# A change to a kernel

A Trainium2 kernel in raw Bass. Each change is traced through the code before it is run; then its result is given, and at the end why.

## The inputs

From the reference program:

~~~python
D_MODEL = 1024
BATCH = 1
SEQ = 128
DEPTH = 2
DEC_BATCH = 1
DEC_SEQ = 512
PAST_LEN = 128
GRID_W = 64
Q_BLOCK = 128
HEAD_DIM = 64
ROPE_BASE = 10000.0
EPS = 1e-6
NEG_INF = -1e30
A_HEADS = 4
A_QK = 32
A_V = 64
B_HEADS = 4
B_KV = 2
WINDOW = 128
C_HEADS = 4
C_KV = 2
D_HEADS = 4
D_Q_LORA = 256
D_KV_LORA = 128
D_NOPE = 64
D_ROPE = 32
D_V = 64
D_QK = D_NOPE + D_ROPE
N_BRANCH = 4
BRANCH_W = 256
PEER_HEADS = 8
PEER_KEYS = 128
PEER_EXPERTS = PEER_KEYS * PEER_KEYS
PEER_QDIM = 256
PEER_HALF = PEER_QDIM // 2
PEER_TOPK = 16
PEER_CHUNK = 128
IN_SIZES = (A_HEADS * 2 * A_QK, A_HEADS * 2 * A_QK, A_HEADS * A_V,
            B_HEADS * HEAD_DIM, B_KV * HEAD_DIM, B_KV * HEAD_DIM,
            C_HEADS * HEAD_DIM, C_KV * HEAD_DIM, C_KV * HEAD_DIM,
            D_Q_LORA, D_KV_LORA, D_ROPE, N_BRANCH * D_MODEL)
IN_COLS = sum(IN_SIZES)
kernel_name = 'hybrid_diffusion_prefix_trunk_step'
~~~

The reference program's inputs, by name, type and shape:

~~~text
x_prompt: float32 [1, 128, 1024]
x_sample: float32 [1, 512, 1024]
c: float32 [1, 1024]
cache_a_k: float32 [1, 2, 128, 4, 2, 32]
cache_a_v: float32 [1, 2, 128, 4, 64]
cache_b_k: float32 [1, 2, 128, 2, 64]
cache_b_v: float32 [1, 2, 128, 2, 64]
cache_c_k: float32 [1, 2, 128, 2, 64]
cache_c_v: float32 [1, 2, 128, 2, 64]
cache_d_ckv: float32 [1, 2, 128, 128]
cache_d_krope: float32 [1, 2, 128, 32]
c_ctx: float32 [1024]
ada_w: float32 [2, 1024, 6144]
ada_b: float32 [2, 6144]
norm1_g: float32 [2, 1024]
norm2_g: float32 [2, 1024]
w_in: float32 [2, 1024, 6304]
a_lam: float32 [2, 4, 32]
a_qk_g: float32 [2, 2, 32]
a_subln_g: float32 [2, 64]
b_sink: float32 [2, 4]
b_qk_g: float32 [2, 2, 64]
c_qk_g: float32 [2, 2, 64]
d_qnorm_g: float32 [2, 256]
d_kvnorm_g: float32 [2, 128]
w_d_qb: float32 [2, 256, 384]
w_d_kvb: float32 [2, 128, 512]
d_qk_g: float32 [2, 2, 96]
w_branch: float32 [2, 4, 256, 1024]
w_out: float32 [2, 1024, 1024]
peer_wq: float32 [2, 1024, 2048]
peer_subkeys: float32 [2, 8, 2, 128, 128]
peer_u: float32 [2, 16384, 1024]
peer_v: float32 [2, 16384, 1024]
~~~

## The kernel

This version passes the check below. Parts that the changes do not touch are left out, as marked.

~~~python
import math
from contextlib import ExitStack
import numpy as np
# ... lines 4 to 9 stand in the diff
AX = mybir.AxisListType
P = 128
D = 1024
DC = D // P
DEPTH = 2
LAT, CTX, PAST = 512, 128, 128
TOK = LAT + CTX
KEYS = LAT + PAST + CTX
NEWK = LAT + PAST
TILES = TOK // P
# ... lines 20 to 23 left out
A_QK, HD, D_QK, D_NOPE, D_ROPE = 32, 64, 96, 64, 32
HEADS = 4
SCALE = {"A": A_QK ** -0.5, "B": HD ** -0.5, "C": HD ** -0.5, "D": D_QK ** -0.5}
PH, PK, TOPK = 8, 128, 16
SUB = 2 * PH
E1 = PK
RING = 4
SLOT = 1280
N_ADA, N_FM, N_V, N_GATE, N_WOUT, N_WQ = 48, 14, 4, 32, 8, 16
B_FM = N_ADA
B_V = B_FM + N_FM
B_DQ = B_V + N_V
B_KV = B_DQ + 1
B_GATE = B_KV + 1
B_WOUT = B_GATE + N_GATE
B_WQ = B_WOUT + N_WOUT
# ... lines 40 to 45 stand in the diff
G_LAM, G_SINK, G_LINIT, G_LREST = 140, 268, 272, 273
G_ALL = 274
# ... lines 48 to 52 left out
class Arena:
    def __init__(self, tensor, start, size):
        self.tensor, self.at, self.end = tensor, start, size
    def take(self, *dims):
        n = int(np.prod(dims))
        ap = self.tensor[:, self.at:self.at + n]
        self.at += n
        assert self.at <= self.end, (self.at, self.end)
        if len(dims) == 2:
            ap = ap.rearrange("p (a b) -> p a b", a=dims[0])
        if len(dims) == 3:
            ap = ap.rearrange("p (a b c) -> p a b c", a=dims[0], b=dims[1])
        return ap
# ... lines 66 to 71 stand in the diff
    NI = len(items)
    ROPED = {"aq", "ak", "bq", "bk", "cq", "ck", "dq", "dk"}
    norm_no = {n: i for i, n in enumerate(n for n in range(NI) if items[n] not in (("qa", 0), ("kr", 0)))}
    rope_no = {n: i for i, n in enumerate(n for n in range(NI) if items[n][0] in ROPED)}
    NN, NR = len(norm_no), len(rope_no)
    at_item = {it: n for n, it in enumerate(items)}
    units = [(br, j, t, hh) for br in "ABCD" for j in range(2) for t in range(TILES) for hh in range(2)]
# ... lines 79 to 85 stand in the diff
        def sem(name):
# ... lines 87 to 92 stand in the diff
        MD = sb("MD", [P, 96])
# ... lines 94 to 101 stand in the diff
            return PF[0:parts, 512 * b:512 * b + n]
        ones, grp32, grp64 = (CN[:, c:c + P] for c in (C_ONES, C_G32, C_G64))
# ... lines 104 to 116 left out
        KT = a.take(5, KEYS)
        KR = a.take(KEYS)
        DK = a.take(HEADS, KEYS)
        QT = a.take(6, TOK)
        DQ = a.take(HEADS, TOK)
        QA = a.take(2, TOK)
        VT = a.take(KTILES, 512)
# ... lines 124 to 146 stand in the diff
        EW = p_.take(3, P)
        EWT = p_.take(3, P)
# ... lines 149 to 157 stand in the diff
        w_used = sem("weights_used")
        cs_ready, mod_copied, lam_sum, lam_exp = sem("cs_ready"), sem("mod_copied"), sem("lam_sum"), sem("lam_exp")
        cs_sig = sem("cs_sig")
        sq_ready, ss_ready, std_ready = sem("norm_squares"), sem("norm_sums"), sem("norm_std")
        pj_ready, y_ready, qs_ready, qstd_ready = sem("proj_ready"), sem("raw_ready"), sem("head_sums"), sem("head_std")
        yn_ready, rot_ready, t1_ready, rope_done = sem("normed"), sem("rotated"), sem("cos_part"), sem("rope_done")
        v_out = sem("v_out")
        st_out = sem("states_out")
        s_ready, nm_ready, exp_done, p_ready = sem("scores"), sem("neg_max"), sem("exp_done"), sem("probs")
        t_ready, pt_ready, pv_done, o_done = sem("probs_turned"), sem("probs_t_out"), sem("pv_done"), sem("heads_out")
        sub_sq, sub_ss, sub_std = sem("sub_squares"), sem("sub_sums"), sem("sub_std")
        g_ready, sg_ready, gm_free = sem("gate_ready"), sem("sigmoid_ready"), sem("gated")
        wo_done, q_done = sem("residual_added"), sem("peer_q_out")
        sc_ready, s_evac, cm_ready, ce_ready, tk_ready = (sem(n) for n in (
# ... lines 172 to 178 stand in the diff
        y_out = sem("y_out")
        idle_cells = iter(range(64))
        def settled(eng):
            n = next(idle_cells)
            cell = IDLE[:, n:n + 1]
            if eng.engine == nc.vector.engine:
                nc.vector.memset(cell, 0.0)
            elif eng.engine == nc.scalar.engine:
                nc.scalar.copy(cell, eps)
            elif eng.engine == nc.gpsimd.engine:
                nc.gpsimd.tensor_tensor(cell, eps, eps, ALU.mult)
            else:
                nc.tensor.matmul(bank(7)[:, 508:510], ident, iota[:, 0:2], start=True, stop=True)
        def phase_end(eng, l, n):
# ... lines 193 to 198 stand in the diff
        @block.sync
        def _(sp):
# ... lines 201 to 206 stand in the diff
            with sp.Fori(0, DEPTH) as l:
                sp.wait_ge(layer_free, l + 1)
                sp.dma_start(GN[:, :], vecs[l]).then_inc(l_in, 16)
                with sp.Fori(0, N_ADA // RING) as i:
                    for k in range(RING):
                        sp.wait_ge(w_used, l * BLOCKS + i * RING + (k + 1))
                        sp.dma_start(WR[:, k, 0:D], ada[l, i * RING + k]).then_inc(w_in[k], 16)
# ... lines 214 to 224 left out
                with sp.Fori(0, N_GATE // RING) as i:
                    for k in range(RING):
                        sp.wait_ge(w_used, l * BLOCKS + i * RING + (B_GATE + k + 1))
                        sp.dma_start(WR[:, k, 0:SLOT], wgate[l, i * RING + k]).then_inc(w_in[k], 16)
                for n in range(N_WOUT):
                    load(l, B_WOUT + n, WR[:, (B_WOUT + n) % RING, 0:D], wout[l, n])
                for n in range(N_WQ):
                    if n == RING:
                        sp.wait_ge(bar, l * (4 * NBAR) + 4 * 6)
# ... lines 234 to 257 stand in the diff
            sp.wait_ge(st_out, 48 * DEPTH)
        @block.tensor
# ... lines 260 to 266 stand in the diff
            for _ in range(2):
                pe.nop().then_inc(gmm_done, 1)
            def both(out, lhsT, rhs, start, stop, n=TOK):
                pe.matmul(out(0, 512), lhsT, rhs(0, 512), start=start, stop=stop)
# ... lines 271 to 276 stand in the diff
            def norm(l, which):
                for c in range(DC):
                    pe.wait_ge(sq_ready, l * (2 * DC) + (which * DC + c + 1))
                    last = both(cols(0), ones, lambda lo, hi: NSQ[:, c, lo:hi], c == 0, c == DC - 1)
                last.then_inc(ss_ready, 1)
            def project(l, n):
                kind, j = items[n]
                base = 1024 * (n % 2)
                if n >= 2:
                    pe.wait_ge(y_ready, l * NI + (n - 1))
                if kind == "dq":
# ... lines 288 to 291 left out
                    for kc in range(2):
                        lhsT = w[:, kc * HEADS * D_QK + j * D_QK:kc * HEADS * D_QK + (j + 1) * D_QK]
                        last = both(cols(base, D_QK), lhsT, lambda lo, hi: QA[:, kc, lo:hi], kc == 0, kc == 1)
                    last.then_inc(w_used if j == HEADS - 1 else pj_ready, 1)
                elif kind == "dk":
                    w = weights(l, B_KV)
# ... lines 298 to 306 stand in the diff
                if n not in norm_no:
                    return
                pe.wait_ge(y_ready, l * NI + (n + 1))
                if norm_no[n] >= 1:
                    pe.wait_ge(qstd_ready, l * NN + norm_no[n])
# ... lines 312 to 318 left out
            def rotate(l, n):
                if n not in rope_no:
                    return
                kind, _ = items[n]
                r = rope_no[n]
                pe.wait_ge(yn_ready, l * NN + (norm_no[n] + 1))
# ... lines 325 to 327 left out
                m = rot32 if kind[0] == "a" else rot96 if kind[0] == "d" else rot64
                pe.matmul(bank(6, LAT, parts), m, YN[0:parts, r % 2, :], start=True, stop=True).then_inc(rot_ready, 1)
# ... lines 330 to 341 stand in the diff
                w = weights(l, B_KV)
                for t in range(KTILES):
                    last = pe.matmul(PF[:, 256 * t:256 * t + 256], KT[:, 4, qcols(t)], w[:, HEADS * D_QK:HEADS * (D_QK + HD)],
                                     start=True, stop=True)
                last.then_inc(w_used, 1)
            def scores(l, u):
                br, j, t, hh = units[u]
                h = 2 * j + hh
                for g in maps_of[u]:
# ... lines 351 to 362 left out
                    at = 1024 * (g % 2)
                    for lo, hi in key_spans(br, t):
                        last = pe.matmul(PF[:, at:at + hi - lo], q, k[:, lo:hi], start=True, stop=True)
                        at += hi - lo
                    last.then_inc(s_ready, 1)
            def turn(l, u):
# ... lines 369 to 372 left out
                for i in range(len(key_tiles(br, t))):
                    last = pe.transpose(PF[:, 2048 + P * i:2048 + P * i + P], PB[:, u % 3, 0, P * i:P * i + P], ident)
                last.then_inc(t_ready, 1)
            def weigh(l, u):
# ... lines 377 to 387 left out
                for i, kt in enumerate(tiles):
                    last = pe.matmul(out, v(kt), PT[:, u % 2, P * i:P * i + P], start=i == 0, stop=i == len(tiles) - 1)
# ... lines 390 to 392 left out
            with pe.Fori(0, DEPTH) as l:
                norm(l, 0)
                with pe.Fori(0, N_ADA // RING) as i:
                    for k in range(RING):
# ... lines 397 to 399 left out
                        for c in range(DC):
                            last = pe.matmul(bank(7, 8)[:, 2 * k:2 * k + 2], WR[:, k, c * P:(c + 1) * P], CS[:, 2 * c:2 * c + 2],
# ... lines 402 to 426 left out
                for j in range(2):
                    pe.wait_ge(sub_sq, l * 2 + (j + 1))
                    both(cols(1024 * j), grp64, lambda lo, hi: HSQ[:, j, lo:hi], True, True).then_inc(sub_ss, 1)
                phase_end(pe, l, 3)
                with pe.Fori(0, DC) as i:
# ... lines 432 to 440 stand in the diff
                                        lambda lo, hi: OUT[:, 2 * k + e, lo:hi], e == 0, e == 1)
                        last.then_inc(w_used, 1)
                pe.wait_ge(gm_free, l * N_GATE + (N_GATE + 2))
                for n in range(N_WOUT):
                    w = weights(l, B_WOUT + n)
                    if n >= 2:
                        pe.wait_ge(wo_done, l * N_WOUT + (n - 1))
                    for c in range(DC):
                        last = both(cols(1024 * (n % 2)), w[:, c * P:(c + 1) * P], lambda lo, hi: YS[:, c, lo:hi],
                                    c == 0, c == DC - 1)
                    last.then_inc(w_used, 1)
                phase_end(pe, l, 4)
# ... lines 453 to 481 stand in the diff
                            pe.wait_ge(g_evac, l * (32 * TILES) + i * 2 + (32 * t + b + 1))
                            for k in range(4):
# ... lines 484 to 509 stand in the diff
                act.nop().then_inc(ge_done, 1)
                act.nop().then_inc(g_evac, 1)
            act.wait_ge(c_in, 32)
            nc.scalar.activation(SM[:, 144:160], CS[:, :], ACT.Sigmoid).then_inc(cs_sig, 1)
# ... lines 514 to 519 left out
            def used(l, n):
                act.wait_ge(w_used, l * BLOCKS + (RING + n + 1))
            def raw(l, n):
                kind, j = items[n]
                base = 1024 * (n % 2)
# ... lines 525 to 536 left out
                before = [m for m in norm_no if m <= n - 2]
# ... lines 538 to 542 left out
            def std(l, n):
                if n not in norm_no:
                    return
                kind, _ = items[n]
# ... lines 547 to 566 left out
            def turned(l, u):
# ... lines 568 to 572 left out
                nc.scalar.copy(PT[:, u % 2, 0:n], PF[:, 2048:2048 + n]).then_inc(pt_ready, 1)
            def heads(l, g):
# ... lines 575 to 587 stand in the diff
                    if s < NI:
                        raw(l, s)
# ... lines 590 to 595 stand in the diff
                act.dma_start(st_kr[l], KR[0:D_ROPE, NEWK:KEYS]).then_inc(st_out, 16)
                act.dma_start(st_v[l], VT[:, 5, :]).then_inc(st_out, 16)
# ... lines 598 to 607 left out
                for j in range(2):
                    act.wait_ge(sub_ss, l * 2 + (j + 1))
                    nc.scalar.activation(HSTD[:, j, :], PF[:, 1024 * j:1024 * j + TOK], ACT.Sqrt, bias=eps,
                                         scale=1.0 / HD).then_inc(sub_std, 1)
                act.wait_ge(st_out, l * 48 + 48)
                settled(act)
# ... lines 614 to 642 stand in the diff
                        for b in range(2):
                            act.wait_ge(gmm_done, l * (32 * TILES) + i * 2 + (32 * t + b + 3))
                            nc.scalar.copy(GB[:, :, bass.ds(i * 8 + 4 * b, 4)],
# ... lines 646 to 663 stand in the diff
                dve.nop().then_inc(ac_done, 1)
            dve.wait_ge(c_in, 32)
            dve.wait_ge(cs_sig, 1)
            nc.vector.tensor_tensor(CS[:, :], CS[:, :], SM[:, 144:160], ALU.mult).then_inc(cs_ready, 1)
            dve.wait_ge(x_in, 16)
            def norm(l, which):
                dve.wait_ge(std_ready, l * 2 + (which + 1))
                nc.vector.reciprocal(NRS, NSTD)
                dve.drain()
                for c in range(DC):
                    nc.vector.tensor_tensor(HT[:, c, :], XT[:, c, :], NRS, ALU.mult)
                dve.drain()
                for c in range(DC):
# ... lines 677 to 682 stand in the diff
                        "ckv": lambda: KT[:, 4, :], "qa": lambda: QA[:, j, :],
                        "dq": lambda: DQ[0:D_QK, j, :], "dk": lambda: DK[0:D_QK, j, :]}[kind]()
# ... lines 685 to 703 left out
            def rope(l, n):
# ... lines 705 to 710 left out
                dve.wait_ge(rot_ready, l * NR + (r + 1))
                nc.vector.tensor_tensor(T2[0:parts, :], bank(6, LAT, parts), TG[0:parts, 2 * tab + 1, :], ALU.mult)
# ... lines 713 to 718 stand in the diff
                    s = slice(g % 8, g % 8 + 1)
                    n = P * len(key_tiles(br, t))
                    at = 1024 * (g % 2)
# ... lines 722 to 773 left out
            with dve.Fori(0, DEPTH) as l:
# ... lines 775 to 827 left out
                for n in range(N_WOUT):
                    dve.wait_ge(w_used, l * BLOCKS + (RING + B_WOUT + n + 1))
                    for g, (lo, hi) in enumerate(((0, LAT), (LAT, TOK))):
                        last = nc.vector.scalar_tensor_tensor(XT[:, n, lo:hi], PF[:, 1024 * (n % 2) + lo:1024 * (n % 2) + hi],
                                                              MD4[:, 2, n, g:g + 1], XT[:, n, lo:hi], ALU.mult, ALU.add)
                    last.then_inc(wo_done, 1)
# ... lines 834 to 839 stand in the diff
                m1, m2 = (x.rearrange("p (h s k) -> p h s k", h=PH, s=TOPK) for x in (S1, S2))
                V4 = V1.rearrange("p (h s) k -> p h s k", s=2)
# ... lines 842 to 848 stand in the diff
                    nc.vector.tensor_tensor(m1, V4[:, :, 0, :].unsqueeze(3).broadcast_to(all4),
                                            V4[:, :, 1, :].unsqueeze(2).broadcast_to(all4), ALU.add)
                    dve.drain()
                    top16(lambda h: CV[:, h, :], lambda h: CIU[:, h, :], lambda h: c1[:, h, :], lambda h: c2[:, h, :], PH)
                    nc.vector.tensor_tensor(CM, CV, CV[:, :, 0:1].broadcast_to([P, PH, TOPK]), ALU.subtract).then_inc(cm_ready, 1)
# ... lines 854 to 877 left out
                    with dve.Fori(0, 16) as i:
                        for b in range(2):
                            dve.wait_ge(gmm_done, l * (32 * TILES) + i * 2 + (32 * t + b + 1))
                            for k in range(4):
                                tok = bass.ds(i * 8 + (4 * b + k), 1)
                                nc.vector.tensor_scalar(HOT[:, b, 2 * k, :], iota, EWT[:, 1, tok], None, ALU.is_equal)
# ... lines 884 to 901 stand in the diff
                for c in range(DC):
# ... lines 903 to 918 stand in the diff
                    if r >= 2:
# ... lines 920 to 927 stand in the diff
    if br == "B":
        return [(LAT, NEWK), (P * max(0, t - 1), P * min(4, t + 2))]
    return [(0, LAT), (LAT, NEWK)]
# ... lines 931 to 975 left out
def kernel(**inputs):
# ... lines 977 to 979 left out
    L = DEPTH
# ... lines 981 to 1032 left out
    uT = x["peer_u"].reshape(L, E1, P, DC, P).transpose(0, 1, 4, 3, 2).reshape(L, E1, P, D)
    vtab = x["peer_v"].reshape(L, E1, P, D)
# ... lines 1035 to 1058 left out
~~~

## The check

Each version is built for the chip and then run in the instruction-level simulator with its race detector on. The run must end, and the outputs must be finite and agree with the reference within bounds. A version can fail by a data race, a semaphore race, a deadlock, NaN or inf, wrong values, a read of memory that it has not written, or a refusal by the build. The simulator fills memory that was never written with NaN and refuses most reads of bytes that still belong to an earlier tile.

## Change 1, to the kernel above

~~~diff
--- before.py
+++ after.py
@@ -4,6 +4,7 @@
 import concourse.bass as bass
 from concourse import mybir
 F32 = mybir.dt.float32
+F32R = mybir.dt.float32r
 U32 = mybir.dt.uint32
 ALU = mybir.AluOpType
 ACT = mybir.ActivationFunctionType
@@ -40,6 +41,8 @@
 BLOCKS = B_WQ + N_WQ
 assert BLOCKS % RING == 0 and B_GATE % RING == 0
 PER_SLOT = BLOCKS // RING
+SPLIT_NO = {n: i for i, n in enumerate([*range(B_FM, B_DQ), *range(B_GATE, B_WOUT), *range(B_WQ, BLOCKS)])}
+N_SPLIT = len(SPLIT_NO)
 G_ADAB, G_N1, G_N2 = 0, 96, 112
 G_AQ, G_AK, G_BQ, G_BK, G_CQ, G_CK = range(128, 134)
 G_QA, G_CKV, G_DQ, G_DK, G_SUB = 134, 136, 137, 138, 139
@@ -66,6 +69,7 @@
 def build(nc, xT, csT, consts, trig, vecs, ada, wfm, wv, wdq, wkv, wgate, wout, wq, subk, uT, vtab,
           cache_k, cache_kr, cache_v, yT, st_k, st_kr, st_v):
     gates = nc.dram_tensor("gates_by_expert", (E1, P, TOK), F32, kind="Internal").ap()
+    sub_rows = nc.dram_tensor("sub_key_scores", (TILES, P, SUB * PK), F32, kind="Internal").ap()
     items = ([("aq", 0), ("aq", 1), ("ak", 0), ("ak", 1), ("bq", 0), ("bq", 1), ("bk", 0), ("cq", 0), ("cq", 1),
               ("ck", 0), ("qa", 0), ("qa", 1), ("ckv", 0), ("kr", 0)]
              + [("dq", h) for h in range(HEADS)] + [("dk", h) for h in range(HEADS)])
@@ -79,7 +83,7 @@
     maps = [(u, m) for u, x in enumerate(units) for m in range(2 if x[0] == "A" else 1)]
     maps_of = [[g for g, (uu, _) in enumerate(maps) if uu == u] for u in range(len(units))]
     NU, NM = len(units), len(maps)
-    NBAR = 8
+    NBAR = 9
     with ExitStack() as ctx:
         def sb(name, shape, dt=F32):
             return ctx.enter_context(nc.sbuf_tensor(name, shape, dt))
@@ -87,6 +91,8 @@
             return ctx.enter_context(nc.semaphore(name))
         XT = sb("XT", [P, DC, TOK])
         HT = sb("HT", [P, DC, TOK])
+        HR = sb("HR", [P, 2, DC, TOK], F32R)
+        UR = sb("UR", [P, 2, 2, D], F32R)
         WR = sb("WR", [P, RING, SLOT])
         CN = sb("CN", [P, C_ALL])
         GN = sb("GN", [P, G_ALL])
@@ -94,8 +100,13 @@
         CS = sb("CS", [P, 16])
         SM = sb("SM", [P, 160])
         IDLE = sb("IDLE", [P, 64])
-        AF = 37500
-        AR = sb("AR", [P, AF])
+        AF = 25300
+        with nc.sbuf_tensor("AR", [P, AF], F32) as AR:
+            pass
+        VR = sb("VR", [P, 4, 2, D], F32R)
+        HB = sb("HB", [P, 4, 2, TOK], F32R)
+        GT = sb("GT", [P, 4, TOK])
+        HW = sb("HW", [P, 4, TOK])
         PS = ctx.enter_context(nc.psum_tensor("PS", [P, 8, 512], F32))
         PF = PS[:, :, :].rearrange("p a b -> p (a b)")
         def bank(b, n=512, parts=P):
@@ -124,23 +135,27 @@
         VD = a.take(KTILES, 256)
         shared = a.at
         q_ = Arena(AR, shared, AF)
-        TG = q_.take(6, LAT)
+        HF = HT[:, :, :].rearrange("p a b -> p (a b)")
+        TG = HF[:, 0:6 * LAT].rearrange("p (a b) -> p a b", a=6)
+        SQX = HF[:, 6 * LAT:6 * LAT + TOK]
         YB, SQ, YN = q_.take(2, KEYS), q_.take(2, KEYS), q_.take(2, LAT)
-        STD, RST = q_.take(2, KEYS), q_.take(KEYS)
-        SQX, T1, T2 = q_.take(TOK), q_.take(2, LAT), q_.take(LAT)
+        RST = q_.take(KEYS)
+        STD = VD.rearrange("p a b -> p (a b)").rearrange("p (a b) -> p a b", a=2)
+        T1 = HF[:, 6 * LAT + TOK:8 * LAT + TOK].rearrange("p (a b) -> p a b", a=2)
+        T2 = RST[:, 0:LAT]
+        OUT = HT
         t_ = Arena(AR, shared, AF)
-        OUT = t_.take(8, TOK)
-        heads_end = t_.at
         PB = t_.take(3, 2, 640)
         PT = t_.take(2, 640)
-        u_ = Arena(AR, heads_end, AF)
+        u_ = Arena(AR, shared, AF)
         HSQ, HSTD, HRS = u_.take(2, TOK), u_.take(2, TOK), u_.take(2, TOK)
         g_ = Arena(AR, 0, shared)
         YS, SG, GM = g_.take(DC, TOK), g_.take(2, TOK), g_.take(2, TOK)
         n_ = Arena(AR, 0, AF)
         NSQ, NSTD, NRS = n_.take(DC, TOK), n_.take(TOK), n_.take(TOK)
         p_ = Arena(AR, 0, AF)
-        PQ, SK = p_.take(SUB, TOK), p_.take(SUB, PK)
+        PQ, SK, SS = p_.take(SUB, TOK), p_.take(SUB, PK), p_.take(2, SUB * PK)
+        p_ = Arena(AR, 0, AF)
         V1, I1, I1F = p_.take(SUB, TOPK), p_.take(SUB, TOPK), p_.take(SUB, TOPK)
         CV, CI, CM, CE = p_.take(PH, TOPK), p_.take(PH, TOPK), p_.take(PH, TOPK), p_.take(PH, TOPK)
         CA, CB, CAF, CBF = p_.take(PH, TOPK), p_.take(PH, TOPK), p_.take(PH, TOPK), p_.take(PH, TOPK)
@@ -149,9 +164,8 @@
         CSUM, CRC = p_.take(PH), p_.take(PH)
         HOT = p_.take(2, 8, P)
         GB = p_.take(P, P)
-        S1, S2 = p_.take(SUB * PK), p_.take(SUB * PK)
-        d_ = Arena(AR, 0, AF)
-        UB, VB, GT, HB, AC = d_.take(4, D), d_.take(8, D), d_.take(8, TOK), d_.take(8, TOK), d_.take(DC, TOK)
+        S1, S2 = (HF[:, 2048 * i:2048 * (i + 1)] for i in range(2))
+        AC = HT
         bar, layer_free = sem("phase_ends"), sem("layer_free")
         c_in, l_in, x_in = sem("consts_in"), sem("layer_in"), sem("x_in")
         w_in = [sem(f"weights_in{k}") for k in range(RING)]
@@ -172,7 +186,10 @@
             "sub_scores", "sub_scores_out", "chosen_minus_max", "chosen_exp", "choice_ready"))
         tr_ready, ewt_ready, hot_ready, gmm_done, g_evac, gd_out = (sem(n) for n in (
             "choice_turned", "choice_t_out", "one_hots", "gates_spread", "gates_copied", "gates_stored"))
-        u_in = [sem(f"u_in{k}") for k in range(4)]
+        hi_ready, split = sem("high_parts"), sem("blocks_split")
+        ss_out, ss_in = [sem(f"sub_scores_stored{k}") for k in range(2)], sem("sub_scores_in")
+        uh_ready, vh_ready, u_split, v_split = (sem(n) for n in ("u_high", "v_high", "u_split", "v_split"))
+        u_in = [sem(f"u_in{k}") for k in range(2)]
         v_in, g_in = [sem(f"v_in{k}") for k in range(2)], [sem(f"g_in{k}") for k in range(2)]
         u_used, ge_done, h_ready, o_ready, ac_done = (sem(n) for n in (
             "u_used", "gelu_done", "gated_gelu", "expert_sums", "expert_sums_added"))
@@ -193,6 +210,8 @@
             eng.drain().then_inc(bar, 1)
             eng.wait_ge(bar, l * (4 * NBAR) + 4 * (n + 1))
             settled(eng)
+        def tiles_of(k):
+            return (TILES + 1 - k) // 2
         def qcols(t):
             return slice(P * t, P * t + P)
         block = ctx.enter_context(nc.Block())
@@ -201,6 +220,9 @@
             sp.dma_start(CN[:, :], consts).then_inc(c_in, 16)
             sp.dma_start(CS[:, :], csT).then_inc(c_in, 16)
             sp.dma_start(XT[:, :, :], xT).then_inc(x_in, 16)
+            def store_gates(l, t):
+                sp.wait_ge(g_evac, l * (32 * TILES) + 32 * (t + 1) + 2)
+                sp.dma_start(gates[:, :, qcols(t)].rearrange("a b t -> b a t"), GB[:, :, :]).then_inc(gd_out, 16)
             def load(l, n, dst, src):
                 sp.wait_ge(w_used, l * BLOCKS + (n + 1))
                 sp.dma_start(dst, src).then_inc(w_in[n % RING], 16)
@@ -234,24 +256,27 @@
                         sp.dma_start(SK[:, :, :], subk[l]).then_inc(l_in, 16)
                     load(l, B_WQ + n, WR[:, (B_WQ + n) % RING, 0:D], wq[l, n])
                 for t in range(TILES):
-                    sp.wait_ge(g_evac, l * (32 * TILES) + 32 * (t + 1) + 2)
-                    sp.dma_start(gates[:, :, qcols(t)].rearrange("a b t -> b a t"), GB[:, :, :]).then_inc(gd_out, 16)
-                with sp.Fori(0, E1 // 8) as i:
-                    for half in range(2):
-                        for k in range(4):
-                            if half == 0 and k == 0:
-                                sp.wait_ge(bar, l * (4 * NBAR) + 4 * 7)
-                                sp.wait_ge(gd_out, l * (16 * TILES) + 16 * TILES)
-                            sp.wait_ge(u_used, l * E1 + i * 8 + (4 * half + k + 1))
-                            sp.dma_start(UB[:, k, :], uT[l, i * 8 + (4 * half + k)]).then_inc(u_in[k], 16)
-                            if k == 0:
-                                sp.wait_ge(o_ready, l * 256 + i * 16 + (8 * half + 8))
-                                sp.dma_start(GT[:, 4 * half:4 * half + 4, :],
-                                             gates[bass.ds(i * 8 + 4 * half, 4)].rearrange("a b t -> b a t")
-                                             ).then_inc(g_in[half], 16)
-                                sp.dma_start(VB[:, 4 * half:4 * half + 4, :],
-                                             vtab[l, bass.ds(i * 8 + 4 * half, 4)].rearrange("a b d -> b a d")
-                                             ).then_inc(v_in[half], 16)
+                    if t == 0:
+                        sp.wait_ge(bar, l * (4 * NBAR) + 4 * 7)
+                    if t >= 1:
+                        sp.wait_ge(tk_ready, l * TILES + t)
+                    sp.dma_start(S1, sub_rows[t]).then_inc(ss_in, 16)
+                    if t >= 1:
+                        store_gates(l, t - 1)
+                store_gates(l, TILES - 1)
+                with sp.Fori(0, E1 // 4) as i:
+                    for k in range(4):
+                        if k == 0:
+                            sp.wait_ge(bar, l * (4 * NBAR) + 4 * 8)
+                            sp.wait_ge(gd_out, l * (16 * TILES) + 16 * TILES)
+                        sp.wait_ge(u_split, l * E1 + i * 4 + (k + 1))
+                        sp.dma_start(WR[:, k % 2, 0:D], uT[l, i * 4 + k]).then_inc(u_in[k % 2], 16)
+                        if k % 2 == 0:
+                            sp.wait_ge(o_ready, l * 512 + i * 16 + (8 * (k // 2) + 8))
+                            sp.dma_start(GT[:, k:k + 2, :], gates[bass.ds(i * 4 + k, 2)].rearrange("a b t -> b a t")
+                                         ).then_inc(g_in[k // 2], 16)
+                        sp.wait_ge(v_split, l * E1 + i * 4 + (k + 1))
+                        sp.dma_start(WR[:, 2 + k % 2, 0:D], vtab[l, i * 4 + k]).then_inc(v_in[k % 2], 16)
             sp.wait_ge(layer_free, DEPTH + 1)
             sp.dma_start(yT, XT[:, :, :]).then_inc(y_out, 16)
             sp.wait_ge(y_out, 16)
@@ -260,7 +285,7 @@
         def _(pe):
             for _ in range(RING):
                 pe.nop().then_inc(w_used, 1)
-            for _ in range(4):
+            for _ in range(2):
                 pe.nop().then_inc(u_used, 1)
             for _ in range(16):
                 pe.nop().then_inc(o_ready, 1)
@@ -271,6 +296,18 @@
                 return pe.matmul(out(512, n), lhsT, rhs(512, n), start=start, stop=stop)
             def cols(base, parts=P):
                 return lambda lo, hi: PF[0:parts, base + lo:base + hi]
+            def split_product(out, part, c, start, stop, whole, spans):
+                for i, (w, h) in enumerate(((0, 0), (0, 1), (1, 0))):
+                    for lo, hi in spans:
+                        last = pe.matmul(out(lo, hi), part(w, c), whole(h, c, lo, hi), start=start and i == 0, stop=stop and i == 2)
+                return last
+            def halves(l, n):
+                m = SPLIT_NO[n]
+                pe.wait_ge(split, l * N_SPLIT + (m + 1))
+                return lambda w, c: UR[:, m % 2, w, c * P:(c + 1) * P]
+            def of_h(h, c, lo, hi):
+                return HR[:, h, c, lo:hi]
+            TWO = ((0, 512), (512, TOK))
             def weights(l, n):
                 pe.wait_ge(w_in[n % RING], l * (16 * PER_SLOT) + 16 * (n // RING + 1))
                 return WR[:, n % RING, :]
@@ -298,9 +335,9 @@
                     both(cols(base, D_QK), w[:, j * D_QK:(j + 1) * D_QK], lambda lo, hi: KT[:, 4, lo:hi], True, False, KEYS)
                     both(cols(base, D_QK), sel_kr, lambda lo, hi: KR[0:D_ROPE, lo:hi], False, True, KEYS).then_inc(pj_ready, 1)
                 else:
-                    w = weights(l, B_FM + n)
+                    part = halves(l, B_FM + n)
                     for c in range(DC):
-                        last = both(cols(base), w[:, c * P:(c + 1) * P], lambda lo, hi: HT[:, c, lo:hi], c == 0, c == DC - 1)
+                        last = split_product(cols(base), part, c, c == 0, c == DC - 1, of_h, TWO)
                     last.then_inc(w_used, 1)
             def head_sums(l, n):
                 kind, _ = items[n]
@@ -330,12 +367,14 @@
             def values(l):
                 pe.wait_ge(y_ready, l * NI + N_FM)
                 for n in range(N_V):
-                    w = weights(l, B_V + n)
+                    pe.wait_ge(split, l * N_SPLIT + (SPLIT_NO[B_V + n] + 1))
+                    w = UR[:, SPLIT_NO[B_V + n] % 2]
                     for t in range(TILES):
                         for cc in range(2):
                             c = 2 * n + cc
-                            last = pe.matmul(bank(t if t < 4 else 7), HT[:, c, qcols(t)], w[:, cc * 512:(cc + 1) * 512],
-                                             start=c == 0, stop=c == DC - 1)
+                            for m, (h, x) in enumerate(((0, 0), (1, 0), (0, 1))):
+                                last = pe.matmul(bank(t if t < 4 else 7), HR[:, h, c, qcols(t)], w[:, x, cc * 512:(cc + 1) * 512],
+                                                 start=c == 0 and m == 0, stop=c == DC - 1 and m == 2)
                     last.then_inc(w_used, 1)
             def d_values(l):
                 pe.wait_ge(y_ready, l * NI + NI)
@@ -432,9 +471,10 @@
                     for k in range(4):
                         pe.wait_ge(w_in[k], l * (16 * PER_SLOT) + i * 16 + 16 * (B_GATE // RING + 1))
                         pe.wait_ge(gm_free, l * N_GATE + i * 4 + (k + 1))
+                        pe.wait_ge(split, l * N_SPLIT + i * 4 + (SPLIT_NO[B_GATE] + k + 1))
                         for c in range(DC):
-                            last = both(cols(1024 * (k % 2)), WR[:, k, c * P:(c + 1) * P], lambda lo, hi: HT[:, c, lo:hi],
-                                        c == 0, c == DC - 1)
+                            last = split_product(cols(1024 * (k % 2)), lambda w, c: UR[:, (SPLIT_NO[B_GATE] + k) % 2, w, c * P:(c + 1) * P],
+                                                 c, c == 0, c == DC - 1, of_h, TWO)
                         last.then_inc(g_ready, 1)
                         for e in range(2):
                             last = both(cols(2048 + 1024 * (k % 2)), WR[:, k, D + e * P:D + (e + 1) * P],
@@ -453,29 +493,26 @@
                 norm(l, 1)
                 phase_end(pe, l, 5)
                 for n in range(N_WQ):
-                    w = weights(l, B_WQ + n)
+                    part = halves(l, B_WQ + n)
                     if n >= 4:
                         pe.wait_ge(q_done, l * N_WQ + (n - 3))
                     for c in range(DC):
-                        last = both(cols(1024 * (n % 4)), w[:, c * P:(c + 1) * P], lambda lo, hi: HT[:, c, lo:hi],
-                                    c == 0, c == DC - 1)
+                        last = split_product(cols(1024 * (n % 4)), part, c, c == 0, c == DC - 1, of_h, TWO)
                     last.then_inc(w_used, 1)
                 pe.wait_ge(q_done, l * N_WQ + N_WQ)
                 pe.wait_ge(l_in, l * 96 + 96)
-                def sub_scores(t):
+                for t in range(TILES):
                     if t >= 1:
                         pe.wait_ge(s_evac, l * TILES + t)
                     for b in range(SUB):
                         last = pe.matmul(PF[:, P * b:P * b + P], PQ[:, b, qcols(t)], SK[:, b, :], start=True, stop=True)
                     last.then_inc(sc_ready, 1)
-                sub_scores(0)
+                phase_end(pe, l, 6)
                 for t in range(TILES):
                     pe.wait_ge(tk_ready, l * TILES + (t + 1))
                     for i in range(3):
                         last = pe.transpose(PF[:, 2048 + P * i:2048 + P * i + P], EW[:, i, :], ident)
                     last.then_inc(tr_ready, 1)
-                    if t + 1 < TILES:
-                        sub_scores(t + 1)
                     with pe.Fori(0, 16) as i:
                         for b in range(2):
                             pe.wait_ge(hot_ready, l * (32 * TILES) + i * 2 + (32 * t + b + 1))
@@ -484,26 +521,26 @@
                                 last = pe.matmul(bank(5 + b)[:, P * k:P * k + P], HOT[:, b, 2 * k, :], HOT[:, b, 2 * k + 1, :],
                                                  start=True, stop=True)
                             last.then_inc(gmm_done, 1)
-                phase_end(pe, l, 6)
-                with pe.Fori(0, E1 // 8) as i:
-                    for k in range(8):
-                        pe.wait_ge(u_in[k % 4], l * (16 * E1 // 4) + i * 32 + (16 * (k // 4) + 16))
-                        pe.wait_ge(ge_done, l * E1 + i * 8 + (k + 1))
+                phase_end(pe, l, 7)
+                with pe.Fori(0, E1 // 4) as i:
+                    for k in range(4):
+                        pe.wait_ge(u_split, l * E1 + i * 4 + (k + 3))
+                        pe.wait_ge(ge_done, l * E1 + i * 4 + (k + 1))
                         for c in range(DC):
-                            last = both(cols(1024 * (k % 2)), UB[:, k % 4, c * P:(c + 1) * P], lambda lo, hi: HT[:, c, lo:hi],
-                                        c == 0, c == DC - 1)
+                            last = split_product(cols(1024 * (k % 2)), lambda w, c: UR[:, k % 2, w, c * P:(c + 1) * P],
+                                                 c, c == 0, c == DC - 1, of_h, TWO)
                         last.then_inc(u_used, 1)
                     for half in range(2):
-                        pe.wait_ge(v_in[half], l * (16 * E1 // 8) + i * 16 + 16)
-                        pe.wait_ge(h_ready, l * E1 + i * 8 + (4 * half + 4))
+                        pe.wait_ge(v_split, l * E1 + i * 4 + (2 * half + 4))
+                        pe.wait_ge(h_ready, l * E1 + i * 4 + (2 * half + 6))
                         for d in range(DC):
-                            pe.wait_ge(ac_done, l * 256 + i * 16 + (8 * half + d + 1))
-                            for k in range(4):
-                                e = 4 * half + k
-                                last = both(cols(2048 + 1024 * (d % 2)), VB[:, e, d * P:(d + 1) * P],
-                                            lambda lo, hi: HB[:, e, lo:hi], k == 0, k == 3)
+                            pe.wait_ge(ac_done, l * 512 + i * 16 + (8 * half + d + 1))
+                            for k in range(2):
+                                e = 2 * half + k
+                                last = split_product(cols(2048 + 1024 * (d % 2)), lambda w, c: VR[:, e, w, c * P:(c + 1) * P], d,
+                                                     k == 0, k == 1, lambda h, c, lo, hi: HB[:, e, h, lo:hi], TWO)
                             last.then_inc(o_ready, 1)
-                phase_end(pe, l, 7)
+                phase_end(pe, l, 8)
         @block.scalar
         def _(act):
             for _ in range(2):
@@ -575,13 +612,29 @@
                 br, j, t, _ = units[2 * g]
                 act.wait_ge(pv_done, l * NU + (2 * g + 2))
                 nc.scalar.copy(OUT[:, 2 * "ABCD".index(br) + j, qcols(t)], bank(6 + g % 2, P)).then_inc(o_done, 1)
+            def sigmoid(l, i, k):
+                act.wait_ge(g_ready, l * N_GATE + i * 4 + (k + 1))
+                act.wait_ge(gm_free, l * N_GATE + i * 4 + (k + 1))
+                nc.scalar.activation(SG[:, k % 2, :], PF[:, 1024 * (k % 2):1024 * (k % 2) + TOK], ACT.Sigmoid).then_inc(sg_ready, 1)
+            def high(l, n):
+                m = SPLIT_NO[n]
+                act.wait_ge(w_in[n % RING], l * (16 * PER_SLOT) + 16 * (n // RING + 1))
+                before = [x for x in SPLIT_NO if SPLIT_NO[x] == m - 2]
+                if before:
+                    used(l, before[0])
+                nc.scalar.copy(UR[:, m % 2, 0, :], WR[:, n % RING, 0:D]).then_inc(hi_ready, 1)
             with act.Fori(0, DEPTH) as l:
                 norm(l, 0)
                 act.wait_ge(lam_sum, l + 1)
                 nc.scalar.activation(LAME, LAMS, ACT.Exp).then_inc(lam_exp, 1)
                 phase_end(act, l, 0)
+                high(l, B_FM)
                 for s in range(NI + 1):
+                    if s + 1 < N_FM + 1:
+                        high(l, B_FM + s + 1)
                     if s == N_FM:
+                        for n in range(1, N_V):
+                            high(l, B_V + n)
                         used(l, B_V + N_V - 1)
                         for t in range(TILES):
                             nc.scalar.copy(VT[:, t if t < 4 else 5, :], bank(t if t < 4 else 7)).then_inc(v_out, 1)
@@ -590,6 +643,7 @@
                     if s >= 1:
                         std(l, s - 1)
                 used(l, B_KV)
+                act.wait_ge(yn_ready, (l + 1) * NN)
                 nc.scalar.copy(VD.rearrange("p a b -> p (a b)"), PF[:, 0:256 * KTILES])
                 phase_end(act, l, 1)
                 act.dma_start(st_k[l], KT[:, :, NEWK:KEYS]).then_inc(st_out, 16)
@@ -614,29 +668,39 @@
                 phase_end(act, l, 3)
                 with act.Fori(0, DC) as i:
                     for k in range(4):
-                        act.wait_ge(g_ready, l * N_GATE + i * 4 + (k + 1))
-                        act.wait_ge(gm_free, l * N_GATE + i * 4 + (k + 1))
-                        nc.scalar.activation(SG[:, k % 2, :], PF[:, 1024 * (k % 2):1024 * (k % 2) + TOK],
-                                             ACT.Sigmoid).then_inc(sg_ready, 1)
+                        m = SPLIT_NO[B_GATE] + k
+                        act.wait_ge(w_in[k], l * (16 * PER_SLOT) + i * 16 + 16 * (B_GATE // RING + 1))
+                        act.wait_ge(w_used, l * BLOCKS + i * 4 + (RING + B_GATE + k - 1))
+                        nc.scalar.copy(UR[:, m % 2, 0, :], WR[:, k, 0:D]).then_inc(hi_ready, 1)
+                        if k >= 1:
+                            sigmoid(l, i, k - 1)
+                    sigmoid(l, i, 3)
                 phase_end(act, l, 4)
                 norm(l, 1)
                 phase_end(act, l, 5)
+                for n in range(2):
+                    high(l, B_WQ + n)
                 for n in range(N_WQ):
-                    act.wait_ge(w_used, l * BLOCKS + (RING + B_WQ + n + 1))
+                    used(l, B_WQ + n)
                     nc.scalar.copy(PQ[:, n, :], PF[:, 1024 * (n % 4):1024 * (n % 4) + TOK]).then_inc(q_done, 1)
-                def sub_scores_out(t):
+                    if n + 2 < N_WQ:
+                        high(l, B_WQ + n + 2)
+                for t in range(TILES):
                     act.wait_ge(sc_ready, l * TILES + (t + 1))
-                    if t >= 1:
-                        act.wait_ge(tk_ready, l * TILES + t)
-                    nc.scalar.copy(S1, PF[:, 0:2048]).then_inc(s_evac, 1)
-                sub_scores_out(0)
+                    if t >= 2:
+                        act.wait_ge(ss_out[t % 2], l * (16 * tiles_of(t % 2)) + 16 * (t // 2))
+                    nc.scalar.copy(SS[:, t % 2, :], PF[:, 0:2048]).then_inc(s_evac, 1)
+                    act.wait_ge(s_evac, l * TILES + (t + 1))
+                    act.dma_start(sub_rows[t], SS[:, t % 2, :]).then_inc(ss_out[t % 2], 16)
+                for k in range(2):
+                    act.wait_ge(ss_out[k], (l + 1) * (16 * tiles_of(k)))
+                    settled(act)
+                phase_end(act, l, 6)
                 for t in range(TILES):
                     act.wait_ge(cm_ready, l * TILES + (t + 1))
                     nc.scalar.activation(CE, CM, ACT.Exp).then_inc(ce_ready, 1)
                     act.wait_ge(tr_ready, l * TILES + (t + 1))
                     nc.scalar.copy(EWT.rearrange("p a b -> p (a b)"), PF[:, 2048:2048 + 3 * P]).then_inc(ewt_ready, 1)
-                    if t + 1 < TILES:
-                        sub_scores_out(t + 1)
                     if t >= 1:
                         act.wait_ge(gd_out, l * (16 * TILES) + 16 * t)
                     with act.Fori(0, 16) as i:
@@ -646,18 +710,29 @@
                                            bank(5 + b).rearrange("p (t e) -> p e t", t=4)).then_inc(g_evac, 1)
                 act.wait_ge(gd_out, l * (16 * TILES) + 16 * TILES)
                 settled(act)
-                phase_end(act, l, 6)
-                with act.Fori(0, E1 // 8) as i:
-                    for k in range(8):
-                        act.wait_ge(u_used, l * E1 + i * 8 + (k + 5))
-                        if k % 4 == 0:
-                            act.wait_ge(o_ready, l * 256 + i * 16 + (2 * k + 8))
-                        nc.scalar.activation(HB[:, k, :], PF[:, 1024 * (k % 2):1024 * (k % 2) + TOK],
-                                             ACT.Gelu).then_inc(ge_done, 1)
                 phase_end(act, l, 7)
+                def gelu(i, k):
+                    act.wait_ge(u_used, l * E1 + i * 4 + (k + 3))
+                    act.wait_ge(h_ready, l * E1 + i * 4 + (k + 1))
+                    nc.scalar.activation(HW[:, k, :], PF[:, 1024 * (k % 2):1024 * (k % 2) + TOK], ACT.Gelu).then_inc(ge_done, 1)
+                with act.Fori(0, E1 // 4) as i:
+                    for k in range(4):
+                        act.wait_ge(u_in[k % 2], l * (8 * E1) + i * 32 + (16 * (k // 2) + 16))
+                        act.wait_ge(u_used, l * E1 + i * 4 + (k + 1))
+                        nc.scalar.copy(UR[:, k % 2, 0, :], WR[:, k % 2, 0:D]).then_inc(uh_ready, 1)
+                        if k >= 1:
+                            gelu(i, k - 1)
+                        act.wait_ge(v_in[k % 2], l * (8 * E1) + i * 32 + (16 * (k // 2) + 16))
+                        if k % 2 == 0:
+                            act.wait_ge(o_ready, l * 512 + i * 16 + (4 * k + 8))
+                        nc.scalar.copy(VR[:, k, 0, :], WR[:, 2 + k % 2, 0:D]).then_inc(vh_ready, 1)
+                    gelu(i, 3)
+                phase_end(act, l, 8)
         @block.vector
         def _(dve):
             dve.nop().then_inc(mod_copied, 1)
+            for _ in range(4):
+                dve.nop().then_inc(h_ready, 1)
             dve.nop().then_inc(layer_free, 1)
             for _ in range(2):
                 dve.nop().then_inc(gm_free, 1)
@@ -677,6 +752,12 @@
                     for g, span in enumerate((slice(0, LAT), slice(LAT, TOK))):
                         nc.vector.tensor_scalar(HT[:, c, span], HT[:, c, span], SC[:, which, c, g:g + 1],
                                                 MD4[:, 3 * which, c, g:g + 1], ALU.mult, ALU.add)
+                dve.drain()
+                for c in range(DC):
+                    nc.vector.tensor_copy(HR[:, 0, c, :], HT[:, c, :])
+                dve.drain()
+                for c in range(DC):
+                    nc.vector.tensor_tensor(HR[:, 1, c, :], HT[:, c, :], HR[:, 0, c, :].bitcast(F32), ALU.subtract)
             def target(kind, j):
                 return {"aq": lambda: QT[:, j, :], "bq": lambda: QT[:, 2 + j, :], "cq": lambda: QT[:, 4 + j, :],
                         "ak": lambda: KT[:, j, :], "bk": lambda: KT[:, 2, :], "ck": lambda: KT[:, 3, :],
@@ -713,6 +794,7 @@
                 dve.drain()
                 dve.wait_ge(t1_ready, l * NR + (r + 1))
                 nc.vector.tensor_tensor(target(kind, j)[:, 0:LAT], T1[0:parts, r % 2, :], T2[0:parts, :], ALU.add).then_inc(rope_done, 1)
+                dve.drain()
             def maxima(l, u):
                 br, j, t, hh = units[u]
                 for g in maps_of[u]:
@@ -834,6 +916,7 @@
                 phase_end(dve, l, 4)
                 norm(l, 1)
                 phase_end(dve, l, 5)
+                phase_end(dve, l, 6)
                 I1U, CIU, CAU, CBU = (x.bitcast(U32) for x in (I1, CI, CA, CB))
                 s1, s2 = (x.rearrange("p (b k) -> p b k", b=SUB) for x in (S1, S2))
                 c1, c2 = (x.rearrange("p (h k) -> p h k", h=PH) for x in (S1, S2))
@@ -842,7 +925,7 @@
                 F4 = I1F.rearrange("p (h s) k -> p h s k", s=2)
                 all4 = [P, PH, TOPK, TOPK]
                 for t in range(TILES):
-                    dve.wait_ge(s_evac, l * TILES + (t + 1))
+                    dve.wait_ge(ss_in, l * (16 * TILES) + 16 * (t + 1))
                     settled(dve)
                     top16(lambda b: V1[:, b, :], lambda b: I1U[:, b, :], lambda b: s1[:, b, :], lambda b: s2[:, b, :], SUB)
                     nc.vector.tensor_copy(I1F, I1U)
@@ -884,18 +967,24 @@
                                 last = nc.vector.tensor_scalar(HOT[:, b, 2 * k + 1, :], iota, EWT[:, 0, tok], EWT[:, 2, tok],
                                                                ALU.is_equal, ALU.mult)
                             last.then_inc(hot_ready, 1)
-                phase_end(dve, l, 6)
-                nc.vector.memset(AC.rearrange("p a b -> p (a b)"), 0.0)
-                with dve.Fori(0, E1 // 8) as i:
-                    for k in range(8):
-                        dve.wait_ge(ge_done, l * E1 + i * 8 + (k + 3))
-                        if k % 4 == 0:
-                            dve.wait_ge(g_in[k // 4], l * (16 * E1 // 8) + i * 16 + 16)
-                        nc.vector.tensor_tensor(HB[:, k, :], HB[:, k, :], GT[:, k, :], ALU.mult).then_inc(h_ready, 1)
+                nc.vector.memset(HF, 0.0)
+                phase_end(dve, l, 7)
+                with dve.Fori(0, E1 // 4) as i:
+                    for k in range(4):
+                        dve.wait_ge(ge_done, l * E1 + i * 4 + (k + 3))
+                        if k % 2 == 0:
+                            dve.wait_ge(g_in[k // 2], l * (4 * E1) + i * 16 + 16)
+                        nc.vector.tensor_tensor(HW[:, k, :], HW[:, k, :], GT[:, k, :], ALU.mult)
+                        dve.drain()
+                        if k % 2 == 0:
+                            dve.wait_ge(o_ready, l * 512 + i * 16 + (4 * k + 8))
+                        nc.vector.tensor_copy(HB[:, k, 0, :], HW[:, k, :])
+                        dve.drain()
+                        nc.vector.tensor_tensor(HB[:, k, 1, :], HW[:, k, :], HB[:, k, 0, :].bitcast(F32), ALU.subtract).then_inc(h_ready, 1)
                     for half in range(2):
                         dve.drain()
                         for d in range(DC):
-                            dve.wait_ge(o_ready, l * 256 + i * 16 + (16 + 8 * half + d + 1))
+                            dve.wait_ge(o_ready, l * 512 + i * 16 + (16 + 8 * half + d + 1))
                             nc.vector.tensor_tensor(AC[:, d, :], AC[:, d, :], PF[:, 2048 + 1024 * (d % 2):2048 + 1024 * (d % 2) + TOK],
                                                     ALU.add).then_inc(ac_done, 1)
                 dve.drain()
@@ -903,16 +992,26 @@
                     for g, (lo, hi) in enumerate(((0, LAT), (LAT, TOK))):
                         nc.vector.scalar_tensor_tensor(XT[:, c, lo:hi], AC[:, c, lo:hi], MD4[:, 5, c, g:g + 1],
                                                        XT[:, c, lo:hi], ALU.mult, ALU.add)
-                phase_end(dve, l, 7)
+                phase_end(dve, l, 8)
                 dve.drain().then_inc(layer_free, 1)
         @block.gpsimd
         def _(pool):
             pool.wait_ge(c_in, 32)
+            for _ in range(2):
+                pool.nop().then_inc(u_split, 1)
+                pool.nop().then_inc(v_split, 1)
+            def low(dst, src, high, sem_):
+                nc.gpsimd.tensor_tensor(dst, src, high.bitcast(F32), ALU.subtract).then_inc(sem_, 1)
+            def low_block(l, n):
+                m = SPLIT_NO[n]
+                pool.wait_ge(hi_ready, l * N_SPLIT + (m + 1))
+                low(UR[:, m % 2, 1, :], WR[:, n % RING, 0:D], UR[:, m % 2, 0, :], split)
             with pool.Fori(0, DEPTH) as l:
                 phase_end(pool, l, 0)
                 pool.wait_ge(l_in, l * 96 + 80)
-                for n, r in rope_no.items():
+                def cos_part(n):
                     kind, _ = items[n]
+                    r = rope_no[n]
                     parts = D_QK if kind in ("dq", "dk") else P
                     tab = {"a": 0, "b": 1, "c": 1, "d": 2}[kind[0]]
                     pool.wait_ge(yn_ready, l * NN + (norm_no[n] + 1))
@@ -920,8 +1019,35 @@
                         pool.wait_ge(rope_done, l * NR + (r - 1))
                     nc.gpsimd.tensor_tensor(T1[0:parts, r % 2, :], YN[0:parts, r % 2, :], TG[0:parts, 2 * tab, :],
                                             ALU.mult).then_inc(t1_ready, 1)
-                for n in range(1, NBAR):
+                low_block(l, B_FM)
+                for s in range(NI + 2):
+                    if s + 1 < N_FM + 1:
+                        low_block(l, B_FM + s + 1)
+                    if s == N_FM:
+                        for n in range(1, N_V):
+                            low_block(l, B_V + n)
+                    if s - 2 in rope_no:
+                        cos_part(s - 2)
+                for n in range(1, 4):
                     phase_end(pool, l, n)
+                with pool.Fori(0, DC) as i:
+                    for k in range(4):
+                        m = SPLIT_NO[B_GATE] + k
+                        pool.wait_ge(hi_ready, l * N_SPLIT + i * 4 + (m + 1))
+                        low(UR[:, m % 2, 1, :], WR[:, k, 0:D], UR[:, m % 2, 0, :], split)
+                phase_end(pool, l, 4)
+                phase_end(pool, l, 5)
+                for n in range(N_WQ):
+                    low_block(l, B_WQ + n)
+                phase_end(pool, l, 6)
+                phase_end(pool, l, 7)
+                with pool.Fori(0, E1 // 4) as i:
+                    for k in range(4):
+                        pool.wait_ge(uh_ready, l * E1 + i * 4 + (k + 1))
+                        low(UR[:, k % 2, 1, :], WR[:, k % 2, 0:D], UR[:, k % 2, 0, :], u_split)
+                        pool.wait_ge(vh_ready, l * E1 + i * 4 + (k + 1))
+                        low(VR[:, k, 1, :], WR[:, 2 + k % 2, 0:D], VR[:, k, 0, :], v_split)
+                phase_end(pool, l, 8)
 def key_spans(br, t):
     if t == TILES - 1:
         return [(NEWK, KEYS)]
~~~

### Trace

1. Hunks in order.
 - F32R, SPLIT_NO and N_SPLIT are added, with a DRAM tensor sub_rows; NBAR goes 8→9.
 - HR and UR are allocated. AR shrinks to 25300 and is released at once; VR, HB, GT, HW follow it.
 - TG, SQX, T1, OUT, S1, S2, AC move into HT. STD moves onto VD and T2 onto RST. PQ, SK, SS get their own arena from 0.
 - Semaphores: hi_ready, split, ss_out, ss_in, uh/vh_ready, u/v_split; u_in has two members.
 - SP: sub_rows loads, store_gates, expert loads into WR.
 - PE: split_product in project, gates, WQ and experts, and the three products written out in `values`; a new phase 6.
 - ACT: high parts, SS stores, gelu into HW. DVE: HR, a rope drain, HB parts. Pool: low parts.

2. Does SBUF still fit? In words: XT 5120, HT 5120, HR 10240, UR 4096, WR 5120, GN 274, MD 96, CS 16, SM 160, IDLE 64, AR 25300 make 55606, or 222424 bytes, plus CN. VR 8192 + HB 5120 + GT 2560 + HW 2560 = 18432 fits in the released AR range. 224 KiB is 229376 bytes, which leaves at most 1738 words for CN; C_ALL is not printed. The old sum was 53470 plus CN, already above 208 KiB, so that lower figure did not bind. Eleven 128-column constants are 1408 words. Open, but probable.

3. Do the arenas fit 25300? KT 3840, KR 768, DK 3072, QT 3840, DQ 2560, QA 1280, VT 3072, VD 1536 put shared at 19968. q_ takes 4864, ending at 24832; t_ takes 5120, ending at 25088; u_ ends at 23808; PQ, SK, SS end at 16384. The choice arena is dominated by GB 16384 and HOT 2048. HF: 3072 + 640 + 1024 = 4736 of 5120. All fit.

4. Are HT's new tenants disjoint in time? norm writes HT, then HR, before phase 0 ends; TG is used in phase 1; OUT is written by `heads` after it; norm(l,1) follows phase 4; S1 is loaded after `4 * 7`; `memset(HF, 0.0)` precedes phase end 7. The TG load lies in left-out SP lines. It comes after the ada loop, but whether it waits for phase 0 is not printed. The cache loads into KT and KR beside it land on NSQ's bytes and would need that wait.

5. STD on VD: ACT waits `yn_ready, (l + 1) * NN` before writing VD, so every normalisation has read STD. T2 on RST: the drain added at the end of rope closes T2's read against the next reciprocal. The reverse, normalise reading RST before rope writes T2, has the read first in program order on DVE; whether a drain stands between the two is not printed, since the lines that could hold one are left out.

6. Split numbering: FM 0..13, V 14..17, gates 18..49, WQ 50..65; N_SPLIT 66. UR slot is m%2. high(m) waits for the use of m-2. m=0,1 wait for nothing, yet phases 8 and 0 separate them from the expert use. m=16 waits on B_V+0, which PE reaches after y_ready 14, given by raw(13) at s=13. m=50 waits on gate 48. hi_ready and split count m+1, each incremented by one in-order engine.

7. Can Pool block the pipeline? At trip s it does low(s+1), then cos_part(s-2). low(s+1) needs high(s+1), which needs project(s-1). That needs at most the ropes of older items, whose cos parts ran in earlier trips. At s=14 the three V lows come before item 12, which is not roped. Last trip s=23 gives item 21. No cycle in printed lines. Pool's `l_in ... + 80` wait now precedes low(B_FM); this would lock only if the hidden SP lines put those loads behind a fifth FM block. Not shown.

8. Gates: ACT waits w_used i*4+RING+B_GATE+k-1, the use of block n-2. For k=0, i=1: 4+4+68-1=75, meaning blocks through 70 are used, which is gate 2. Correct. high(k) precedes sigmoid(k-1), but block k-2 needs only sigmoid(k-4), already issued. PE waits 18+k+1+4i; Pool waits the same in hi_ready.

9. Sub scores: tiles_of(0)=3, tiles_of(1)=2. Waits: t=2 →16, t=3 →16, t=4 →32. The DMA waits s_evac t+1, so ACT's copy is complete before the DMA reads. The closing waits are 48 and 32 at l=0. SP loads after phase 6, so DRAM is written. ss_in 16(t+1) is exact, since load t waits for tk_ready t. The gate store for t-1 follows load t and holds back nothing that load needs.

10. Phase ends: Pool prints 0, 1-3, 4..8; the other engines gain 6 and shift to 8. With `4 * 6` for SK, `4 * 7` and `4 * 8` the numbers agree. IDLE cells: 36 from phases, four on ACT, five on DVE make 45 of 64, plus hidden ones.

11. Experts, block j. u_split starts at 2: SP waits j+1 (j-2 split), PE waits j+3 (j split). u_used starts at 2: ACT waits j+1 before UR, j+3 before gelu. ge_done starts at 2. h_ready starts at 4: gelu waits j+1, so HW[k]'s previous DVE reads are done; PE waits 2*half+6. v_split 2*half+4 matches two initial increments. o_ready has 16 initial: GT, VR and HB wait i*16+8, then +16, the same half of the previous trip. i=31: 504 and 512, reached from trip 30. Layer totals: u_in and v_in 1024=8*E1, g_in 512=4*E1, o_ready and ac_done 512.

12. Could the expert loop lock? PE does four u blocks, then two halves; DVE does four k, then the halves. ACT's k=2 VR copy and SP's k=2 GT load need only the previous trip's second half. Block k needs gelu(k-2), issued in ACT's trip k-1. No cycle. GB bytes under VR and GT are free because ACT waits for gd_out before phase end 7.

13. Operands: each split matmul has F32R on both sides, written as F32R by copy or subtract. Pool touches only SBUF. Spans of 512 and 128 lie in separate banks, and `start` is set only on the first product of each sum in each bank. The dropped low×low term is tiny, so precision stays close. DVE drains separate HW, HB high and HB low; ACT and DVE read banks that PE is not writing.

14. Weighing: no printed line fails. What remains is the CN size, the hidden TG load and hidden DVE order around RST. The riskiest new access is VR/HB/GT over the released AR; the gd_out wait with phase end 7 closes it. Forecast: it passes.

Verdict before the run: it passes the check (chance of passing: 77 in 100).

### Result

The version passed the check.

## Why change 1 passed

A near version failed with a semaphore race:

~~~text
SemaphoreRace: Activation (I-7330) waits for semaphore $157 sub_scores_stored >= 16, which can be met by Activation (I-7319) (incremented it to 16) and also by Activation (I-7325) (incremented it to 32): on hardware the wait may pass after either.
~~~

From that version to this one:

~~~diff
--- before.py
+++ after.py
@@ -188,5 +188,5 @@
             "choice_turned", "choice_t_out", "one_hots", "gates_spread", "gates_copied", "gates_stored"))
         hi_ready, split = sem("high_parts"), sem("blocks_split")
-        ss_out, ss_in = sem("sub_scores_stored"), sem("sub_scores_in")
+        ss_out, ss_in = [sem(f"sub_scores_stored{k}") for k in range(2)], sem("sub_scores_in")
         uh_ready, vh_ready, u_split, v_split = (sem(n) for n in ("u_high", "v_high", "u_split", "v_split"))
         u_in = [sem(f"u_in{k}") for k in range(2)]
@@ -211,4 +211,6 @@
             eng.wait_ge(bar, l * (4 * NBAR) + 4 * (n + 1))
             settled(eng)
+        def tiles_of(k):
+            return (TILES + 1 - k) // 2
         def qcols(t):
             return slice(P * t, P * t + P)
@@ -256,5 +258,5 @@
                 for t in range(TILES):
                     if t == 0:
-                        sp.wait_ge(ss_out, l * (16 * TILES) + 16 * TILES)
+                        sp.wait_ge(bar, l * (4 * NBAR) + 4 * 7)
                     if t >= 1:
                         sp.wait_ge(tk_ready, l * TILES + t)
@@ -687,10 +689,11 @@
                     act.wait_ge(sc_ready, l * TILES + (t + 1))
                     if t >= 2:
-                        act.wait_ge(ss_out, l * (16 * TILES) + 16 * (t - 1))
+                        act.wait_ge(ss_out[t % 2], l * (16 * tiles_of(t % 2)) + 16 * (t // 2))
                     nc.scalar.copy(SS[:, t % 2, :], PF[:, 0:2048]).then_inc(s_evac, 1)
                     act.wait_ge(s_evac, l * TILES + (t + 1))
-                    act.dma_start(sub_rows[t], SS[:, t % 2, :]).then_inc(ss_out, 16)
-                act.wait_ge(ss_out, l * (16 * TILES) + 16 * TILES)
-                settled(act)
+                    act.dma_start(sub_rows[t], SS[:, t % 2, :]).then_inc(ss_out[t % 2], 16)
+                for k in range(2):
+                    act.wait_ge(ss_out[k], (l + 1) * (16 * tiles_of(k)))
+                    settled(act)
                 phase_end(act, l, 6)
                 for t in range(TILES):
~~~

The easiest place to break is the reuse of `SS[:, t % 2, :]`. ACT starts the store of tile 0, then of tile 1, and before tile 2 must know that store 0 has read its slot.

In the near version both stores incremented one `ss_out`, and the t=2 wait was `16 * (t - 1)` = 16. The message says the wait for >= 16 can be met by I-7319 (to 16) or by I-7325 (to 32); these are likely stores 0 and 1.

The DMA page states the rule: DMAs finish on up to 16 engines independently and not in FIFO order. With two in flight on one semaphore, increments of the later can fill the count of the earlier.

Here `ss_out[t % 2]` gives each slot its own semaphore. With five tiles the waits are 16 at t=2, 16 at t=3 and 32 at t=4. At each, the slot's next store is not yet issued, so only the earlier stores of that slot can supply the count.

The closing waits ask for 48 and 32 at l=0, the full totals of three and two stores. They stand before ACT's `phase_end(act, l, 6)`, and SP loads `sub_rows` only after `4 * 7` on `bar`. That phase wait replaces SP's own wait on the shared `ss_out`.

On a chip. No chip run of this version is shown, and a pass in the simulator leaves that open.

The trace in hindsight. The forecast was right. Step 9 decided the near version's spot: it recounted tiles 3 and 2, waits 16, 16 and 32, and closing waits 48 and 32. It did not say that a wait for only the first of two stores in flight on one semaphore would race, and step 14 ranked the reuse of AR's bytes as riskier.

Steps 2, 4, 5, 7 and 10 leaned on left-out lines. For this checker the pass settles step 2's doubt over `C_ALL`, step 4's over the `TG` and cache loads, step 5's over `RST`, step 7's over the `l_in` wait and step 10's over further IDLE cells.

To carry over. When a change adds DMA stores from alternating slots, check each mid-stream wait for other DMAs in flight on the same semaphore. Where such a wait leaves out a DMA that is ordered neither after the wait nor after the DMAs it counts, give each in-flight slot its own semaphore, with per-slot totals recounted when the tile count is odd.
